# A change to a kernel

A Trainium2 kernel in raw Bass. Each change is traced through the code before it is run; then its result is given, and at the end why.

## The inputs

From the reference program:

~~~python
D_MODEL = 1024
BATCH = 1
SEQ = 256
DEPTH = 1
CHUNK = 64
EXPAND = 2
E_A = EXPAND * D_MODEL // 2
E_B = EXPAND * D_MODEL // 2
A_GROUPS = 8
A_BLOCK = 128
B_GROUPS = 8
CONV_WIDTH = 31
PLE_DIM = 256
NORM_EPS = 1e-6
LN_EPS = 1e-5
N_IN = 3 * E_A + 3 * E_B + 2 * D_MODEL
SPLIT_IDX = [E_A, 2 * E_A, 3 * E_A, 3 * E_A + E_B, 3 * E_A + 2 * E_B,
             3 * E_A + 3 * E_B, 3 * E_A + 3 * E_B + D_MODEL]
HEAD_DIM = 64
N_HEADS_A = 8
N_HEADS_B = 8
D_A = N_HEADS_A * HEAD_DIM
D_B = N_HEADS_B * HEAD_DIM
N_IDX_HEADS = 8
IDX_DIM = 64
D_RNN = 512
N_RNN_BLOCKS = 8
RNN_BLOCK = D_RNN // N_RNN_BLOCKS
CONV_WIDTH_2 = 4
LRU_C = 8.0
D_FF = 4 * D_MODEL
MOBA_BLOCK = 256
MOBA_TOPK = 3
DSA_MAX_TOPK = 256
Q_BLOCK = 128
N_BUCKETS = 32
MAX_DISTANCE = 128
N_BRANCHES = 3
N_ATTN_HEADS = N_HEADS_A + N_HEADS_B
EPS = 1e-6
NEG = -1e30
D_IN = sum(IN_SPLITS)
IN_OFFSETS = tuple(int(o) for o in np.cumsum(IN_SPLITS)[:-1])
_drawn_inputs = setup_inputs
def setup_inputs(seed=0):
    out = dict(first_inputs(seed))
    for name, value in second_inputs(seed + 1).items():
        if name != "x":
            out[name + "_2"] = value
    return out
def setup_inputs(seed=0):
    import zlib
    import numpy as np
    out = dict(_drawn_inputs(seed))
    spreads = {}
    factors = {'b_in': 3.315,
     'a_ln_g': 3.936,
     'a_ln_b': 6.404,
     'b_conv_b': 4.24,
     'b_gn_g': 3.392,
     'b_gn_b': 6.577,
     'ple_norm_g': 9.977,
     'b_r_2': 8.0,
     'b_i_2': 7.289,
     'a_bs': 2.895}
    for name, (base, spread) in spreads.items():
        noise = np.random.default_rng([zlib.crc32(name.encode()), seed]).standard_normal(out[name].shape)
        drawn = base * np.exp(spread * noise) if base else spread * noise
        out[name] = __import__('jax').numpy.asarray(drawn.astype(out[name].dtype))
    for name, factor in factors.items():
        out[name] = (out[name] * factor).astype(out[name].dtype)
    return out
~~~

## The kernel

This version passes the check below. Parts that the changes do not touch are left out, as marked.

~~~python
import numpy as np
import concourse.bass as bass
from concourse import mybir
from contextlib import ExitStack
F32 = mybir.dt.float32
F32R = mybir.dt.float32r
ALU = mybir.AluOpType
ACT = mybir.ActivationFunctionType
P = 128
S = 256
D = 1024
KD = D // P
# ... lines 13 to 19 left out
NT = 4
# ... lines 21 to 23 left out
NEG = -1e30
TAKEN = -3e38
EPS = 1e-6
LN_EPS = 1e-5
IDX_SCALE = (HEADS ** -0.5) * (DH ** -0.5)
UW = 2048
SLOTS = 3
LRU_C = 8.0
C_BIN, C_NORM, C_CONVB, C_GNG, C_GNB, C_PLE, C_FIN, C_MIX = 0, 64, 72, 80, 88, 96, 104, 112
D_MLP, D_CW2, D_CB2, D_BR, D_BI, D_LAM, D_LNG, D_LNB = 0, 8, 24, 28, 32, 36, 40, 48
def plan_units():
# ... lines 35 to 37 left out
    for kind, n in (("v", 4), ("u", 4), ("za", 4), ("zb", 4), ("ga", 4), ("gb", 4), ("pa", 4), ("pb", 4),
                    ("ple", 1), ("out", 4), ("ple2", 1), ("gate", 4), ("qi", 2), ("ki", 1), ("xc", 2),
                    ("yc", 2), ("kb", 2), ("qb", 2), ("vb", 2), ("qa", 2), ("ka", 2), ("va", 2),
                    ("g2", 12), ("pc2", 2), ("pb2", 2), ("pa2", 2), ("wo", 4), ("up", 1)):
# ... lines 42 to 46 left out
FIRST = {}
for _c, (_kind, _j) in enumerate(UNITS):
    if _j == 0:
        FIRST[_kind] = _c
ACT_DRAINS = ("ab", "ag", "v", "u", "za", "zb", "ga", "gb", "up")
DVE_DRAINS = ("pa", "pb", "out", "gate", "qi", "ki", "xc", "yc", "kb", "qb", "vb", "qa", "ka", "va", "g2",
              "pc2", "pb2", "pa2", "wo")
# ... lines 54 to 60 stand in the diff
HEAD_AT = 64
PAIRS = HEADS
ALONE_FROM, ALONE_END = 3, FIRST["gb"]
# ... lines 64 to 67 left out
def shared(c):
    return c < SHARED_END and UNITS[c][0] not in ("ki", "ple", "ple2")
# ... lines 70 to 78 left out
def block_program(nc, I, onehot, causal, scratch, out):
    ctx = ExitStack()
    with ctx:
# ... lines 82 to 89 left out
        b_hi, b_lo = sb("b_hi", [P, KD, S], F32R), sb("b_lo", [P, KD, S], F32R)
        c_hi, c_lo = sb("c_hi", [P, NT, S], F32R), sb("c_lo", [P, NT, S], F32R)
        xT = sb("xT", [P, KD, S])
# ... lines 93 to 101 left out
        sq1 = conv
# ... lines 103 to 112 left out
        sq2 = reg_d[:, 0:UW].rearrange("p (t s) -> p t s", t=KD)
        qi = reg_d[:, 0:1024].rearrange("p (t s) -> p t s", t=NT)
        ki = reg_d[:, 1024:1280]
# ... lines 116 to 150 left out
        rv_sb = reg_s[:, 2060:2444]
# ... lines 152 to 155 left out
        o1024 = sb("o1024", [P, P])
# ... lines 157 to 160 left out
        vec2 = sb("vec2", [P, 56])
        fm = sb("fm", [P, KD])
        r_bc = sb("r_bc", [P, S])
        r8_bc = sb("r8_bc", [P, S])
        r2_bc = sb("r2_bc", [P, S])
        r3_bc = sb("r3_bc", [P, S])
# ... lines 167 to 177 left out
        sp = sb("sp", [P, 8, NT])
# ... lines 179 to 183 left out
        M = [ctx.enter_context(nc.psum_tensor(f"misc{i}", [P, 512], F32)) for i in range(5)]
        names = """loaded0 loaded1 loaded2 ki_loaded x_loaded0 x_loaded1 vec_loaded vec2_loaded early_loaded
# ... lines 186 to 190 left out
            ya_lo yb_hi yb_lo mg_hi mg_lo x1_hi x1_lo sq_ready ms_ready r1_std gate_sig x2_ready
            b2_hi b2_lo sq12 ms2_ready s2_std s3_pre s3_std rb_ready rcol_T rcol_ready gfree dots
            relu_done sc_step bias_rows_T rv_ready heads_ready sq_summed y_mm pool_lo_ready scratch_stored
            bias_loaded0 bias_loaded1 xcc_ready ri_ready ri_act lru_act lru_dve yc_act g_act
# ... lines 195 to 201 stand in the diff
        bias_reloaded = [sems["bias_reloaded0"], sems["bias_reloaded1"]]
        Sm = sems
        block = ctx.enter_context(nc.Block())
# ... lines 205 to 207 left out
        def ring_view(ring, c):
            kind = UNITS[c][0]
            if kind == "ki":
# ... lines 211 to 213 left out
        off2 = {"qa": 0, "ka": 512, "va": 1024, "qb": 1536, "kb": 2048, "vb": 2560, "qi": 3072, "ki": 3584,
# ... lines 215 to 260 left out
        def _(sy):
# ... lines 262 to 264 left out
            def load(c):
# ... lines 266 to 271 left out
                if kind == "ki":
                    dst = slot3(raw, c % SLOTS, KD)
                    for half in range(2):
                        sy.dma_start(dst[:, :, 64 * half:64 * half + 64],
                                     w2[:, :, off2["ki"]:off2["ki"] + 64]).then_inc(Sm["ki_loaded"], 16)
# ... lines 277 to 281 left out
            for c in range(LOOP0):
# ... lines 283 to 307 left out
                if c == FIRST["gate"]:
                    sy.wait_ge(Sm["rv_ready"], 2)
# ... lines 310 to 337 left out
        def _(gp):
            for t, val in ((ident, 0.0), (ones, 1.0), (o128, 1.0 / P), (o1024, 1.0 / D)):
                gp.memset(t[:, :], val).then_inc(Sm["consts"], 1)
            gp.memset(sel_var[:, :, :], 0.0).then_inc(Sm["consts"], 1)
            gp.memset(sel_bc[:, :, :], 0.0).then_inc(Sm["consts"], 1)
            gp.wait_ge(Sm["consts"], 6)
            gp.affine_select(out=ident[:, :], in_=ident[:, :], compare_op=ALU.not_equal, fill=1.0, base=0,
                             pattern=[[-1, P]], channel_multiplier=1).then_inc(Sm["consts"], 1)
            gp.affine_select(out=sel_var[:, :, :], in_=sel_var[:, :, :], compare_op=ALU.not_equal, fill=1.0 / P,
                             base=0, pattern=[[1, NT], [-1, NT]], channel_multiplier=0).then_inc(Sm["consts"], 1)
# ... lines 348 to 354 stand in the diff
                if shared(c):
                    gp.wait_ge(Sm["hi_ready"], c + 1)
                    for w0 in (0, POOL_WORDS) if pool_alone(c) else (POOL_WORDS,):
                        cols = slice(w0, w0 + POOL_WORDS)
                        gp.tensor_tensor(wlo[:, c % SLOTS, cols], raw[:, c % SLOTS, cols],
                                         whi[:, c % SLOTS, cols].bitcast(F32), ALU.subtract
                                         ).then_inc(Sm["pool_lo_ready"], 1)
                if FIRST["out"] + 2 < c <= FIRST["out"] + 5:
                    n = c - FIRST["out"] - 2
                    gp.wait_ge(Sm["sq_ready"], n + 1)
                    if n > 1:
                        gp.wait_ge(Sm["sq_summed"], n - 1)
                    gp.tensor_tensor(sq1[:, 0:2, :], sq1[:, 0:2, :], sq1[:, 2 * n:2 * n + 2, :], ALU.add
# ... lines 368 to 371 left out
                if kind == "ag":
                    gp.wait_ge(Sm["act_drained"], c - 1)
                    a, g = (2 * j) % 3, (2 * j + 1) % 3
                    gp.tensor_tensor(h_pad[:, 2 * j:2 * j + 2, PAD:PAD + S],
                                     tmp[:, a, :].rearrange("p (t s) -> p t s", t=2),
                                     tmp[:, g, :].rearrange("p (t s) -> p t s", t=2), ALU.mult
                                     ).then_inc(Sm["h_ready"], 1)
                elif kind == "za":
                    gp.wait_ge(Sm["act_drained"], c - 1)
# ... lines 381 to 386 stand in the diff
                if h >= 2:
                    gp.wait_ge(Sm["z_ready"], h - 1)
                bt = bias_t[:, (h // 2) % 2, h % 2, :]
                gp.tensor_tensor(bkm[h % 2][:, 0:S], bt, keep[:, 0:S], ALU.add).then_inc(Sm["bkm_ready"], 1)
                gp.tensor_tensor(bkm[h % 2][:, S:S + P], bt[:, P:S], keep[:, S:S + P], ALU.add
                                 ).then_inc(Sm["bkm_ready"], 1)
                if h % 2:
                    pair = h // 2 + 2
                    gp.wait_ge(Sm["bkm_ready"], 2 * (h + 1))
                    load_bias(gp, pair)
            for pair in range(6, 8):
                gp.wait_ge(Sm["z_ready"], 2 * (pair - 1))
                load_bias(gp, pair)
        @block.scalar
        def _(act):
            chain = [0]
            def link(ins):
                chain[0] += 1
                ins.then_inc(Sm["achain"], 1)
                act.wait_ge(Sm["achain"], chain[0])
            act.wait_ge(Sm["consts"], 9)
            act.activation(table_probe[:, :], ones[0:1, 0:1], ACT.Sqrt)
            def hi(c):
                act.wait_ge(loaded[c % SLOTS], 16 * (c // SLOTS + 1))
                if UNITS[c][0] == "ki":
                    act.wait_ge(Sm["ki_loaded"], 32)
                if c >= SLOTS:
                    act.wait_ge(Sm["multiplied"], c - SLOTS + 1)
                act.activation(ring_view(whi, c), ring_view(raw, c), ACT.Copy).then_inc(Sm["hi_ready"], 1)
# ... lines 416 to 420 left out
            act.activation(rstd[:, :], rinv[:, :], ACT.Sqrt).then_inc(Sm["rstd_ready"], 1)
            hi(0)
            for k in range(KD):
                act.wait_ge(Sm["xn_ready"], k + 1)
                act.activation(a_hi[:, k, :], xn[:, k, :], ACT.Copy).then_inc(Sm["in_hi"], 1)
            hi(1)
            def drain_tiles(c, dst, func, col):
                act.wait_ge(Sm["multiplied"], c + 1)
                for n in range(2):
                    ins = act.activation(dst(n), U[c % SLOTS][:, S * n:S * n + S], func,
                                         bias=vec[:, col + n:col + n + 1])
# ... lines 432 to 435 left out
            def take_tmp():
# ... lines 437 to 440 left out
                elif n >= 11:
                    act.wait_ge(Sm["u_gated"], n - 10)
                return n % 3
            def gn_square(b):
                act.wait_ge(Sm["d_ready"], 2 * (b + 1))
                act.activation(gn_sq, conv[:, 4 * b:4 * b + 4, :], ACT.Square).then_inc(Sm["gsq_ready"], 1)
            def gn_std(b):
                act.wait_ge(Sm["gvar_ready"], b + 1)
                act.activation(gs, M[2][0:NT, 0:S], ACT.Sqrt, bias=LN_EPS).then_inc(Sm["gstd_ready"], 1)
            def gn_silu(b):
                act.wait_ge(Sm["hn_ready"], 2 * (b + 1))
                for t in range(4 * b, 4 * b + 4):
                    act.activation(conv[:, t, :], conv[:, t, :], ACT.Silu, bias=vec[:, C_GNB + t:C_GNB + t + 1],
                                   scale=vec[:, C_GNG + t:C_GNG + t + 1]).then_inc(Sm["silu_ready"], 1)
            for c in range(1, FIRST["pa"] + 1):
                kind, j = UNITS[c - 1]
                col = C_BIN + off1[kind] // P + 2 * j
# ... lines 458 to 460 left out
                if kind == "ab":
                    drain_tiles(c - 1, tmp_tile(take_tmp()), ACT.Identity, col)
                elif kind == "ag":
                    drain_tiles(c - 1, tmp_tile(take_tmp()), ACT.Sigmoid, col)
# ... lines 465 to 471 left out
                elif kind == "u":
                    drain_tiles(c - 1, lambda n, j=j: u_act[:, 2 * j + n, :], ACT.Gelu_apprx_tanh, col)
                elif kind == "za":
                    drain_tiles(c - 1, tmp_tile(take_tmp()), ACT.Silu, col)
                elif kind == "zb":
                    if j == 0:
                        act.wait_ge(Sm["wsT_ready"], 2)
                    drain_tiles(c - 1, lambda n, j=j: z_b[:, 2 * j + n, :], ACT.Silu, col)
                elif kind == "ga":
                    act.wait_ge(Sm["ya_lo"], j + 1)
                    drain_tiles(c - 1, lambda n, j=j: gate_a[:, 2 * j + n, :], ACT.Sigmoid, col)
                elif kind == "gb":
                    act.wait_ge(Sm["y_a"], j + 1)
                    drain_tiles(c - 1, lambda n, j=j: gate_b[:, 2 * j + n, :], ACT.Sigmoid, col)
# ... lines 486 to 495 left out
                if c == FIRST["u"] + 1:
                    act.wait_ge(Sm["vvar_ready"], 1)
                    act.activation(rstd[:, :], rinv[:, :], ACT.Sqrt).then_inc(Sm["vstd_ready"], 1)
# ... lines 499 to 511 left out
            hi(c + 3)
            gn_std(1)
            hi(c + 4)
            gn_silu(1)
            act.wait_ge(Sm["multiplied"], FIRST["pa"])
            for b in range(2):
                act.wait_ge(Sm["yb_ready"], 2 * (b + 1))
                act.activation(a_hi[:, 4 * b:4 * b + 4, :], conv[:, 4 * b:4 * b + 4, :], ACT.Copy
                               ).then_inc(Sm["yb_hi"], 1)
            hi(c + 5)
            for j in range(4):
                hi(FIRST["pb"] + 2 + j)
                act.wait_ge(Sm["mg_added"], j + 1)
# ... lines 525 to 530 stand in the diff
                act.wait_ge(Sm["dve_drained"], drained_count(c))
                for k in (2 * j, 2 * j + 1):
                    act.activation(a_hi[:, k, :], xT[:, k, :], ACT.Copy, scale=vec[:, C_PLE + k:C_PLE + k + 1]
# ... lines 534 to 564 stand in the diff
                    act.wait_ge(Sm["sc_step"], 2 * (h - 1))
                act.activation(relu_t[h % 2], M[h % 4][:, 0:384], ACT.Relu).then_inc(Sm["relu_done"], 1)
            def exps(h):
                act.wait_ge(Sm["z_ready"], h + 1)
                for r, cols in ((1, slice(0, S)), (0, slice(S, S + P))):
                    act.activation(z[h % 2][:, cols], z[h % 2][:, cols], ACT.Exp, bias=nmx[:, h, r:r + 1],
                                   accum_out=rs[:, h, r:r + 1]).then_inc(Sm["exp_done"], 1)
            def copy_pT(h):
# ... lines 573 to 575 left out
                act.activation(pT[h % 2], M[2 + h % 2][:, 0:384], ACT.Copy).then_inc(Sm["pT_copied"], 1)
# ... lines 577 to 580 left out
            for c in range(FIRST["qi"] + 1, FIRST["pc2"] + 1):
# ... lines 582 to 590 left out
                if c == LRU_AT + 1:
                    for t in range(NT):
                        act.wait_ge(Sm["ri_ready"], t + 1)
                        act.activation(lru_r[:, t, :], M[t][:, 0:S], ACT.Sigmoid, bias=vec2[:, D_BR + t:D_BR + t + 1])
                        act.activation(lru_i[:, t, :], M[t][:, S:2 * S], ACT.Sigmoid,
                                       bias=vec2[:, D_BI + t:D_BI + t + 1]).then_inc(Sm["ri_act"], 1)
                if c == LRU_AT + 2:
                    for t in range(NT):
                        col = sp[:, 7, t:t + 1]
                        if t == 0:
                            act.wait_ge(Sm["ri_act"], NT)
                            act.wait_ge(Sm["lam_ready"], 1)
# ... lines 603 to 605 left out
                if c == LRU_AT + 3:
                    act.wait_ge(Sm["lru_dve"], 1)
                    act.activation(lru_b, lru_b, ACT.Sqrt, scale=-1.0).then_inc(Sm["lru_act"], 1)
                if c == LRU_AT + 5:
                    act.wait_ge(Sm["lru_dve"], 4)
                    act.activation(c_hi[:, :, :], lru_a, ACT.Copy).then_inc(Sm["yc_hi"], 1)
# ... lines 612 to 618 left out
                t, odd = divmod(c - HEAD_AT, 2)
# ... lines 620 to 628 left out
            for j in range(6):
                if j < 4:
                    hi(FIRST["pc2"] + 3 + j)
                if j >= 4:
                    for half in range(2):
                        n = 2 * (j - 4) + half
                        act.wait_ge(Sm["mg_added"], 4 + n + 1)
                        act.activation(b_hi[:, 2 * n:2 * n + 2, :], merged[:, 2 * n:2 * n + 2, :], ACT.Copy,
                                       scale=0.5).then_inc(Sm["m2_hi"], 1)
# ... lines 638 to 660 left out
            def hi_at(slot, count_loaded, count_mult):
                act.wait_ge(loaded[slot], count_loaded)
                act.wait_ge(Sm["multiplied"], count_mult)
                act.activation(whi[:, slot, :], raw[:, slot, :], ACT.Copy).then_inc(Sm["hi_ready"], 1)
            def loop_body(i, last=False):
                for q in range(PAIRS_A_TURN):
                    for half in range(2):
# ... lines 668 to 671 left out
                        if half == 1:
# ... lines 673 to 678 left out
                            act.activation(b_hi[:, b:b + 2, :], tmp[:, 1, :].rearrange("p (t s) -> p t s", t=2),
                                           ACT.Copy).then_inc(Sm["h_hi"], 1)
# ... lines 681 to 684 left out
            for r in range(NR):
# ... lines 686 to 689 left out
                act.activation(rstd[:, r:r + 1], rinv[:, r:r + 1], ACT.Sqrt).then_inc(Sm["fin_std"], 1)
        @block.vector
        def _(ve):
            chain = [0]
            def link(ins):
                chain[0] += 1
                ins.then_inc(Sm["vchain"], 1)
                ve.wait_ge(Sm["vchain"], chain[0])
            def col(t, n):
                return t[:, n:n + 1]
            def lo(c):
                if pool_alone(c):
                    return
                ve.wait_ge(Sm["hi_ready"], c + 1)
                dst, src, part = ring_view(wlo, c), ring_view(raw, c), ring_view(whi, c)
                if shared(c):
                    dst, src, part = (ap[:, 0:UW - POOL_WORDS] for ap in (dst, src, part))
                ve.tensor_tensor(dst, src, part.bitcast(F32), ALU.subtract).then_inc(Sm["lo_ready"], 1)
            def split_lo(dst, src, part, done):
                ve.tensor_tensor(dst, src, part.bitcast(F32), ALU.subtract).then_inc(Sm[done], 1)
# ... lines 710 to 713 left out
            ve.reciprocal(rinv[:, :], rinv[:, :]).then_inc(Sm["rinv_ready"], 1)
# ... lines 715 to 738 left out
            ve.tensor_copy(vec2[:, :], M[4][:, 384:440]).then_inc(Sm["vecs_ready"], 1)
# ... lines 740 to 743 left out
            def conv_taps(n):
                for _ in range(n):
# ... lines 746 to 756 left out
                    if k == 0:
                        ve.wait_ge(Sm["h_ready"], pair + 2)
                        ve.tensor_scalar(dst, h_pad[:, t, 0:S], col(w_conv, t), col(vec, C_CONVB + t),
                                         ALU.mult, ALU.add).then_inc(Sm["tap"], 1)
                    else:
                        ve.scalar_tensor_tensor(dst, h_pad[:, t, k:k + S], col(w_conv, k * KD + t), acc,
                                                ALU.mult, ALU.add).then_inc(Sm["tap"], 1)
            def gn_center(b):
                for h in range(2):
                    ve.wait_ge(Sm["conv_mean"], 2 * b + h + 1)
                    tiles = conv[:, 4 * b + 2 * h:4 * b + 2 * h + 2, :]
                    ve.tensor_tensor(tiles, tiles, two(M[h][:, :]), ALU.subtract).then_inc(Sm["d_ready"], 1)
            def gn_recip(b):
                ve.wait_ge(Sm["gstd_ready"], b + 1)
                ve.reciprocal(gr, gs).then_inc(Sm["grcp_ready"], 1)
# ... lines 772 to 783 left out
            for c in range(1, FIRST["pa"] + 1):
# ... lines 785 to 793 left out
                if c == 4:
                    for b in range(4):
                        ve.wait_ge(Sm["xT_raw"], b + 1)
                        ve.tensor_copy(xT[:, 2 * b:2 * b + 2, :], two(M[b][:, :])).then_inc(Sm["xT_raw_ready"], 1)
# ... lines 798 to 806 left out
                if kind == "v" and j == 3:
# ... lines 808 to 811 left out
                    ve.reciprocal(rinv[:, :], rinv[:, :]).then_inc(Sm["vvar_ready"], 1)
                if kind == "u" and j == 1:
                    ve.wait_ge(Sm["vstd_ready"], 1)
                    for r in range(NR):
                        ve.tensor_scalar(v_rows[:, r, :], v_rows[:, r, :], mv[:, r, 0:1], rstd[:, r:r + 1],
                                         ALU.subtract, ALU.mult).then_inc(Sm["vn_ready"], 1)
                if kind == "za":
# ... lines 819 to 821 left out
                    for g in (2 * j, 2 * j + 1):
                        ve.scalar_tensor_tensor(mix[:, g, :].rearrange("p (b i) -> p b i", b=NR),
# ... lines 824 to 826 left out
                                                ).then_inc(Sm["mix_ready"], 1)
                    ve.wait_ge(Sm["mix_ready"], 2 * (j + 1))
                    ve.wait_ge(Sm["u_gated"], j + 1)
# ... lines 830 to 871 left out
            for j in range(4):
                c = FIRST["pb"] + j
                lo(c + 2)
# ... lines 875 to 880 left out
                ve.tensor_tensor(tiles, tiles, two(tmp[:, j % 3, :]), ALU.add).then_inc(Sm["mg_added"], 1)
                ve.wait_ge(Sm["mg_hi"], j + 1)
                split_lo(b_lo[:, 2 * j:2 * j + 2, :], tiles, b_hi[:, 2 * j:2 * j + 2, :], "mg_lo")
            ve.wait_ge(Sm["late_loaded"], 16 * 7)
# ... lines 885 to 894 stand in the diff
                ve.wait_ge(Sm["multiplied"], c + 1)
                tiles = xT[:, 2 * j:2 * j + 2, :]
                if j == 0:
                    ve.wait_ge(Sm["xT_raw_ready"], 4)
                ve.tensor_tensor(tiles, tiles, two(U[c % SLOTS][:, :]), ALU.add).then_inc(Sm["dve_drained"], 1)
                for k in (2 * j, 2 * j + 1):
                    ve.wait_ge(Sm["x1_hi"], k + 1)
# ... lines 902 to 925 stand in the diff
                ve.wait_ge(Sm["multiplied"], c + 1)
                if j == 3:
# ... lines 928 to 953 stand in the diff
            bc8 = r8_bc[:, :].rearrange("p (a s) -> p a s", a=1).to_broadcast([P, 2, S])
            def score_step(h):
                ve.wait_ge(Sm["relu_done"], h + 1)
                for r, cols in ((1, slice(0, S)), (0, slice(S, S + P))):
# ... lines 958 to 960 left out
                    else:
                        ve.wait_ge(Sm["sc_step"], 2 * h - (r == 1))
                        ve.scalar_tensor_tensor(score[:, cols], relu_t[h % 2][:, cols], wi[:, r, h:h + 1],
                                                score[:, cols], ALU.mult, ALU.add).then_inc(Sm["sc_step"], 1)
# ... lines 965 to 976 left out
            def logits(h):
# ... lines 978 to 988 left out
                for r, cols, b in ((1, slice(0, S), b1), (0, slice(S, S + P), b0)):
                    ve.tensor_tensor_reduce(out=z[h % 2][:, cols], in0=M[h % 2][:, cols], in1=b, scale=1.0,
                                            scalar=-3.4e38, op0=ALU.add, op1=ALU.max, accum_out=mx[:, h, r:r + 1]
                                            ).then_inc(Sm["mx_ready"], 1)
                ve.wait_ge(Sm["mx_ready"], 2 * (h + 1))
# ... lines 994 to 1003 left out
            for c in range(FIRST["qi"] + 1, FIRST["pc2"] + 1):
# ... lines 1005 to 1007 left out
                if kind == "qi":
                    drain(d, qi[:, 2 * j:2 * j + 2, :], bc)
                elif kind == "ki":
# ... lines 1011 to 1014 left out
                    ve.tensor_tensor(ki, U[d % SLOTS][:, 0:S], r_bc[:, :], ALU.mult).then_inc(Sm["rcol_ready"], 1)
# ... lines 1016 to 1031 left out
                elif kind in ("vb", "va"):
# ... lines 1033 to 1038 left out
                elif kind == "g2":
                    if j >= 3:
                        ve.wait_ge(Sm["g_act"], j - 2)
                    elif j == 0:
# ... lines 1043 to 1048 stand in the diff
                if IDX_AT < c <= IDX_AT + 4:
                    for h in (2 * (c - IDX_AT - 1), 2 * (c - IDX_AT - 1) + 1):
                        score_step(h)
                if c == IDX_AT + 4:
                    for r, cols in ((1, slice(0, S)), (0, slice(S, S + P))):
                        ve.wait_ge(Sm["sc_step"], 16)
                        ve.wait_ge(Sm["late_loaded"], 16 * 7)
                        ve.scalar_tensor_tensor(score[:, cols], score[:, cols], IDX_SCALE, causal_sb[:, cols],
                                                ALU.mult, ALU.add).then_inc(Sm["sc_step"], 1)
                if kind == "xc" and j == 1:
                    ve.wait_ge(Sm["xcc_ready"], 1)
                    ve.wait_ge(Sm["dve_drained"], drained_count(d))
                    for k in range(TAPS2):
                        for t in range(NT):
# ... lines 1063 to 1066 left out
                            else:
                                ve.wait_ge(Sm["xcc_ready"], NT * (k - 1) + t + 2)
                                ve.scalar_tensor_tensor(xcc[:, t, :], xc[:, t, k:k + S],
                                                        col(vec2, D_CW2 + NT * k + t), xcc[:, t, :], ALU.mult,
                                                        ALU.add).then_inc(Sm["xcc_ready"], 1)
                if TOP_AT <= c < TOP_AT + 4:
                    top_rounds(KEEP // 8 // 4)
                if c == TOP_AT + 4:
                    ve.wait_ge(Sm["km_step"], 4 * (KEEP // 8))
                    ve.tensor_scalar(keep, score, -2e38, NEG, ALU.is_gt, ALU.mult).then_inc(Sm["km_ready"], 2)
# ... lines 1077 to 1096 left out
                t, odd = divmod(c - HEAD_AT, 2)
# ... lines 1098 to 1118 left out
                    dst = tiles if kind == "pc2" else two(tmp[:, half, :])
# ... lines 1120 to 1149 left out
            for j in range(4):
# ... lines 1151 to 1153 left out
                if j == 0:
                    ve.wait_ge(Sm["x3_ready"], KD)
                ve.tensor_tensor(tiles, tiles, two(U[c % SLOTS][:, :]), ALU.add).then_inc(Sm["dve_drained"], 1)
# ... lines 1157 to 1167 left out
            ve.reciprocal(rr[:, 0, :], rinv[:, :]).then_inc(Sm["r4_ready"], 1)
# ... lines 1169 to 1204 left out
            for r in range(NR):
                ve.wait_ge(Sm["fin_ssq"], r + 1)
                link(ve.tensor_scalar(rinv[:, r:r + 1], ssq[:, r:r + 1], 1.0 / D, EPS, ALU.mult, ALU.add))
                ve.reciprocal(rinv[:, r:r + 1], rinv[:, r:r + 1]).then_inc(Sm["fin_inv"], 1)
# ... lines 1209 to 1214 left out
        def _(pe):
# ... lines 1216 to 1250 left out
            def arriving(units, h, l, arrive, early=6, between=None):
                def tile_products(c, k):
                    hs, ls = slot3w(whi, c % SLOTS, KD), slot3w(wlo, c % SLOTS, KD)
                    for n in range(2):
                        dst, cols = U[c % SLOTS][:, S * n:S * n + S], slice(P * n, P * n + P)
                        pe.matmul(dst, hs[:, k, cols], h[:, k, :], start=k == 0 and n == 0, stop=False,
                                  skip_group_check=True)
                        pe.matmul(dst, ls[:, k, cols], h[:, k, :], start=False, stop=False, skip_group_check=True)
                        arrive(k, 1)
                        ins = pe.matmul(dst, hs[:, k, cols], l[:, k, :], start=False, stop=k == KD - 1,
                                        skip_group_check=True)
                    return ins
                for c in units:
                    begin(c)
                    for k in range(early):
                        arrive(k, 0)
                        tile_products(c, k)
                if between is not None:
                    between()
                for c in units:
                    for k in range(early, KD):
                        arrive(k, 0)
                        ins = tile_products(c, k)
                    ins.then_inc(Sm["multiplied"], 1)
            def arrival(hi_done, lo_done, tiles_each=1, before=0):
                def arrive(k, part):
                    pe.wait_ge(Sm[lo_done if part else hi_done], before + k // tiles_each + 1)
                return arrive
# ... lines 1279 to 1305 left out
            def conv_mean(b):
                pe.wait_ge(Sm["tap"], TAPS * NT * (b + 1))
                if b == 0:
                    pe.wait_ge(Sm["mix_ready"], KD)
# ... lines 1310 to 1377 left out
            columns(FIRST["pa"] + 1, b_hi, b_lo)
            conv_bc(1)
            columns(FIRST["pa"] + 2, b_hi, b_lo)
            columns(FIRST["pa"] + 3, b_hi, b_lo)
# ... lines 1382 to 1387 left out
                    ins = product(M[bank + n // 2][:, S * (n % 2):S * (n % 2) + S],
                                  weights(c % SLOTS, 2, P * n, P * n + P), tiles(c_hi, c_lo), 2)
                ins.then_inc(Sm["multiplied"], 1)
# ... lines 1391 to 1401 stand in the diff
            per_layer(FIRST["ple2"], 2)
            def mean_square():
                pe.wait_ge(Sm["sq_summed"], 3)
                pe.wait_ge(Sm["rv_ready"], 2)
                for k in range(2):
                    ins = pe.matmul(M[4][:, 0:S], o1024[:, :], sq1[:, k, :], start=k == 0, stop=k == 1)
                ins.then_inc(Sm["ms_ready"], 1)
# ... lines 1409 to 1423 stand in the diff
                    pe.wait_ge(Sm["relu_done"], 2 * (pair - 1))
                banks = [M[(2 * pair) % 4], M[(2 * pair + 1) % 4]]
                for bank, q in zip(banks, halves):
                    pe.matmul(bank[:, 0:S], qi[q, pair, P:S], ki[q, :], start=True, stop=True)
                for bank, q in zip(banks, halves):
                    pe.matmul(bank[:, S:S + P], qi[q, pair, 0:P], ki[q, 0:P], start=True, stop=True
# ... lines 1430 to 1464 left out
            def attention(c):
                t, odd = divmod(c - HEAD_AT, 2)
                if not odd:
                    if 1 <= t <= PAIRS:
                        probs_T(t - 1)
                    if 0 <= t < PAIRS:
# ... lines 1471 to 1477 stand in the diff
                elif kind == "ki":
                    begin(c)
                    product(U[c % SLOTS][:, 0:S], weights(c % SLOTS, KD, 0, P), tiles(b_hi, b_lo), KD)
                    for r in range(NR):
                        ins = product(U[c % SLOTS][:, S + HEADS * r:S + HEADS * r + HEADS], row_tiles(b_hi, b_lo, r),
                                      weights(c % SLOTS, KD, P, P + HEADS), KD)
# ... lines 1484 to 1490 stand in the diff
                        ins = pe.matmul(M[3][:, r:r + 1], r_bc[0:1, P * r:P * r + P], ones[0:1, 0:1], start=True,
                                        stop=True)
                    ins.then_inc(Sm["rcol_T"], 1)
                if IDX_AT <= c < IDX_AT + 4:
                    if c == IDX_AT:
                        pe.wait_ge(Sm["dve_drained"], drained_count(FIRST["ki"]))
# ... lines 1497 to 1610 left out
~~~

## The check

Each version is built for the chip and then run in the instruction-level simulator with its race detector on. The run must end, and the outputs must be finite and agree with the reference within bounds. A version can fail by a data race, a semaphore race, a deadlock, NaN or inf, wrong values, a read of memory that it has not written, or a refusal by the build. The simulator fills memory that was never written with NaN and refuses most reads of bytes that still belong to an earlier tile.

## Change 1, to the kernel above

~~~diff
--- before.py
+++ after.py
@@ -54,7 +54,7 @@
 TAPS_A_STEP = 9
 GN_AT = 22
 POOL_WORDS = 1024
-SHARED_END = 64
+SHARED_END = 28
 IDX_AT = 54
 TOP_AT = 58
 LRU_AT = 58
@@ -195,7 +195,7 @@
             km_ready bkm_ready s_mm z_ready exp_done p_ready t_mm pT_copied pv_mm o_hi o_lo yc_hi
             yc_lo m2_hi m2_lo x4_hi x4_lo x4T x4_copied r4_ssq r4_ready sq_up h_hi h_lo fin_y
             fin_ssq fin_inv fin_std fin_out stored bias_reloaded0 bias_reloaded1 mg_added km_step
-            mx_ready x3_ready u_gated mix_ready lam_abs lam_exp lam_ready""".split()
+            mx_ready x3_ready u_gated mix_ready sq1_done sq2_done sq1_summed sq2_summed s2_ready r2_done lam_abs lam_exp lam_ready""".split()
         sems = {n: sem(n) for n in names}
         loaded = [sems["loaded0"], sems["loaded1"], sems["loaded2"]]
         bias_loaded = [sems["bias_loaded0"], sems["bias_loaded1"]]
@@ -348,7 +348,7 @@
             gp.affine_select(out=sel_bc[:, :, :], in_=sel_bc[:, :, :], compare_op=ALU.not_equal, fill=1.0, base=0,
                              pattern=[[-1, NT], [0, P]], channel_multiplier=1).then_inc(Sm["consts"], 1)
             gp.memset(h_pad[:, :, 0:PAD], 0.0).then_inc(Sm["h_ready"], 1)
-            for c in range(SHARED_END):
+            for c in range(FIRST["gate"] + 1):
                 if c == FIRST["pa"] + 4:
                     gp.wait_ge(Sm["yb_ready"], 4)
                     gp.memset(w_gates, 0.0).then_inc(Sm["gfree"], 1)
@@ -381,6 +381,17 @@
                     gp.tensor_tensor(u_act[:, 2 * j:2 * j + 2, :], u_act[:, 2 * j:2 * j + 2, :],
                                      tmp[:, (8 + j) % 3, :].rearrange("p (t s) -> p t s", t=2), ALU.mult
                                      ).then_inc(Sm["u_gated"], 1)
+            for n in range(1, 4):
+                gp.wait_ge(Sm["sq1_done"], n + 1)
+                if n > 1:
+                    gp.wait_ge(Sm["sq1_summed"], n - 1)
+                gp.tensor_tensor(sq1[:, 0:2, :], sq1[:, 0:2, :], sq1[:, 2 * n:2 * n + 2, :], ALU.add
+                                 ).then_inc(Sm["sq1_summed"], 1)
+                gp.wait_ge(Sm["sq2_done"], n + 1)
+                if n > 1:
+                    gp.wait_ge(Sm["sq2_summed"], n - 1)
+                gp.tensor_tensor(sq2[:, 0:2, :], sq2[:, 0:2, :], sq2[:, 2 * n:2 * n + 2, :], ALU.add
+                                 ).then_inc(Sm["sq2_summed"], 1)
             gp.wait_ge(Sm["km_ready"], 2)
             for h in range(HEADS):
                 wait_bias(gp, h // 2)
@@ -525,6 +536,8 @@
                 act.activation(b_hi[:, 2 * j:2 * j + 2, :], merged[:, 2 * j:2 * j + 2, :], ACT.Copy
                                ).then_inc(Sm["mg_hi"], 1)
             hi(FIRST["out"] + 1)
+            act.wait_ge(Sm["lam_abs"], 1)
+            act.activation(sp[:, 1, :], sp[:, 0, :], ACT.Exp, scale=-1.0).then_inc(Sm["lam_exp"], 1)
             for j in range(4):
                 c = FIRST["out"] + j
                 hi(c + 2)
@@ -534,31 +547,32 @@
                                    ).then_inc(Sm["x1_hi"], 1)
                 act.activation(sq1[:, 2 * j:2 * j + 2, :], xT[:, 2 * j:2 * j + 2, :], ACT.Square
                                ).then_inc(Sm["sq_ready"], 1)
-            act.wait_ge(Sm["lam_abs"], 1)
-            act.activation(sp[:, 1, :], sp[:, 0, :], ACT.Exp, scale=-1.0).then_inc(Sm["lam_exp"], 1)
             hi(FIRST["gate"] + 1)
+            hi(FIRST["gate"] + 2)
             act.wait_ge(Sm["ms_ready"], 1)
             act.activation(r3_bc[:, :], M[4][:, 0:S], ACT.Sqrt, bias=EPS).then_inc(Sm["r1_std"], 1)
+            def gated_hi(j):
+                for k in (2 * j, 2 * j + 1):
+                    act.activation(b_hi[:, k, :], xT[:, k, :], ACT.Copy, scale=fm[:, k:k + 1]
+                                   ).then_inc(Sm["b2_hi"], 1)
             for j in range(4):
                 c = FIRST["gate"] + j
                 act.wait_ge(Sm["dve_drained"], drained_count(c))
                 act.activation(tmp[:, j % 3, :], tmp[:, j % 3, :], ACT.Sigmoid).then_inc(Sm["gate_sig"], 1)
+                hi(c + 3)
+                act.wait_ge(Sm["x2_ready"], j + 1)
                 if j < 3:
-                    hi(c + 2)
-                act.wait_ge(Sm["x2_ready"], j + 1)
-                for k in (2 * j, 2 * j + 1):
-                    act.activation(b_hi[:, k, :], xT[:, k, :], ACT.Copy, scale=fm[:, k:k + 1]
-                                   ).then_inc(Sm["b2_hi"], 1)
-                act.activation(sq1[:, 2 * j:2 * j + 2, :], xT[:, 2 * j:2 * j + 2, :], ACT.Square)
+                    gated_hi(j)
+                act.activation(sq1[:, 2 * j:2 * j + 2, :], xT[:, 2 * j:2 * j + 2, :], ACT.Square
+                               ).then_inc(Sm["sq1_done"], 1)
                 for k in (2 * j, 2 * j + 1):
                     ins = act.activation(sq2[:, k, :], xT[:, k, :], ACT.Square, scale=vec[:, C_FIN + k:C_FIN + k + 1])
-                ins.then_inc(Sm["sq12"], 1)
-            hi(FIRST["qi"] + 1)
-            hi(FIRST["qi"] + 2)
+                ins.then_inc(Sm["sq2_done"], 1)
+            gated_hi(3)
             act.wait_ge(Sm["ms2_ready"], 1)
-            act.activation(r3_bc[:, :], M[4][:, 0:S], ACT.Sqrt, bias=EPS).then_inc(Sm["s2_std"], 1)
+            act.activation(r2_bc[:, :], M[4][:, 0:S], ACT.Sqrt, bias=EPS).then_inc(Sm["s2_std"], 1)
             act.wait_ge(Sm["s3_pre"], 1)
-            act.activation(r3_bc[:, :], r8_bc[:, :], ACT.Sqrt, bias=EPS).then_inc(Sm["s3_std"], 1)
+            act.activation(r3_bc[:, :], r8_bc[:, :], ACT.Sqrt).then_inc(Sm["s3_std"], 1)
             def relus(h):
                 act.wait_ge(Sm["dots"], h + 1)
                 if h >= 2:
@@ -885,10 +899,25 @@
             ve.tensor_copy(heads_sb.rearrange("b (h a) -> b h a", a=COPIES),
                            relb_sb.rearrange("b (h a) -> b h a", a=1).to_broadcast([32, 2 * HEADS, COPIES])
                            ).then_inc(Sm["heads_ready"], 1)
+            lam = vec2[:, D_LAM:D_LAM + NT]
+            ve.scalar_tensor_tensor(sp[:, 0, :], lam, -1.0, lam, ALU.mult, ALU.max).then_inc(Sm["lam_abs"], 1)
             lo(FIRST["out"] + 1)
-            ve.wait_ge(Sm["bias_rows_T"], 1)
-            ve.tensor_copy(rv_sb[:, 0:S], M[4][:, 0:S]).then_inc(Sm["rv_ready"], 1)
-            ve.memset(rv_sb[:, S:384], NEG).then_inc(Sm["rv_ready"], 1)
+            def log_first():
+                ve.wait_ge(Sm["lam_exp"], 1)
+                link(ve.tensor_scalar(sp[:, 2, :], sp[:, 1, :], 2.0, None, ALU.add))
+                link(ve.reciprocal(sp[:, 3, :], sp[:, 2, :]))
+                link(ve.tensor_tensor(sp[:, 2, :], sp[:, 1, :], sp[:, 3, :], ALU.mult))
+                link(ve.tensor_tensor(sp[:, 3, :], sp[:, 2, :], sp[:, 2, :], ALU.mult))
+                link(ve.tensor_scalar(sp[:, 4, :], sp[:, 3, :], 1.0 / 15, 1.0 / 13, ALU.mult, ALU.add))
+            def log_terms(*odds):
+                for odd in odds:
+                    link(ve.tensor_tensor(sp[:, 4, :], sp[:, 4, :], sp[:, 3, :], ALU.mult))
+                    link(ve.tensor_scalar(sp[:, 4, :], sp[:, 4, :], 1.0 / odd, None, ALU.add))
+            def log_last():
+                link(ve.scalar_tensor_tensor(sp[:, 4, :], sp[:, 4, :], 2.0, sp[:, 2, :], ALU.mult, ALU.mult))
+                link(ve.tensor_scalar(sp[:, 5, :], lam, -1.0, 0.0, ALU.mult, ALU.max))
+                link(ve.tensor_tensor(sp[:, 6, :], sp[:, 4, :], sp[:, 5, :], ALU.add))
+                ve.tensor_scalar(sp[:, 7, :], sp[:, 6, :], -LRU_C, None, ALU.mult).then_inc(Sm["lam_ready"], 1)
             for j in range(4):
                 c = FIRST["out"] + j
                 lo(c + 2)
@@ -902,24 +931,26 @@
                     ve.scalar_tensor_tensor(a_lo[:, k, :], xT[:, k, :], col(vec, C_PLE + k),
                                             a_hi[:, k, :].bitcast(F32), ALU.mult, ALU.subtract
                                             ).then_inc(Sm["x1_lo"], 1)
-            lam = vec2[:, D_LAM:D_LAM + NT]
-            ve.scalar_tensor_tensor(sp[:, 0, :], lam, -1.0, lam, ALU.mult, ALU.max).then_inc(Sm["lam_abs"], 1)
-            ve.wait_ge(Sm["lam_exp"], 1)
-            link(ve.tensor_scalar(sp[:, 2, :], sp[:, 1, :], 2.0, None, ALU.add))
-            link(ve.reciprocal(sp[:, 3, :], sp[:, 2, :]))
-            link(ve.tensor_tensor(sp[:, 2, :], sp[:, 1, :], sp[:, 3, :], ALU.mult))
-            link(ve.tensor_tensor(sp[:, 3, :], sp[:, 2, :], sp[:, 2, :], ALU.mult))
-            link(ve.tensor_scalar(sp[:, 4, :], sp[:, 3, :], 1.0 / 15, 1.0 / 13, ALU.mult, ALU.add))
-            for odd in (11, 9, 7, 5, 3, 1):
-                link(ve.tensor_tensor(sp[:, 4, :], sp[:, 4, :], sp[:, 3, :], ALU.mult))
-                link(ve.tensor_scalar(sp[:, 4, :], sp[:, 4, :], 1.0 / odd, None, ALU.add))
-            link(ve.scalar_tensor_tensor(sp[:, 4, :], sp[:, 4, :], 2.0, sp[:, 2, :], ALU.mult, ALU.mult))
-            link(ve.tensor_scalar(sp[:, 5, :], lam, -1.0, 0.0, ALU.mult, ALU.max))
-            link(ve.tensor_tensor(sp[:, 6, :], sp[:, 4, :], sp[:, 5, :], ALU.add))
-            ve.tensor_scalar(sp[:, 7, :], sp[:, 6, :], -LRU_C, None, ALU.mult).then_inc(Sm["lam_ready"], 1)
+                if j == 0:
+                    log_first()
+                    log_terms(11)
+                    ve.wait_ge(Sm["bias_rows_T"], 1)
+                    ve.tensor_copy(rv_sb[:, 0:S], M[4][:, 0:S]).then_inc(Sm["rv_ready"], 1)
+                    ve.memset(rv_sb[:, S:384], NEG).then_inc(Sm["rv_ready"], 1)
+                elif j == 1:
+                    log_terms(9, 7, 5)
+                elif j == 2:
+                    log_terms(3, 1)
+                    log_last()
             lo(FIRST["gate"] + 1)
             ve.wait_ge(Sm["r1_std"], 1)
             link(ve.reciprocal(r_bc[:, :], r3_bc[:, :]))
+            def gated_lo(j):
+                for k in (2 * j, 2 * j + 1):
+                    ve.wait_ge(Sm["b2_hi"], k + 1)
+                    ve.scalar_tensor_tensor(b_lo[:, k, :], xT[:, k, :], col(fm, k),
+                                            b_hi[:, k, :].bitcast(F32), ALU.mult, ALU.subtract
+                                            ).then_inc(Sm["b2_lo"], 1)
             for j in range(4):
                 c = FIRST["gate"] + j
                 bc = r_bc[:, :].rearrange("p (a s) -> p a s", a=1).to_broadcast([P, 2, S])
@@ -928,26 +959,20 @@
                     ve.wait_ge(Sm["x2_ready"], 1)
                 ve.tensor_tensor(two(tmp[:, j % 3, :]), two(U[c % SLOTS][:, :]), bc, ALU.mult
                                  ).then_inc(Sm["dve_drained"], 1)
+                if j:
+                    gated_lo(j - 1)
+                lo(c + 2)
                 ve.wait_ge(Sm["gate_sig"], j + 1)
                 link(ve.tensor_tensor(tmp[:, j % 3, :], tmp[:, j % 3, :], M[j][:, :], ALU.mult))
                 tiles = xT[:, 2 * j:2 * j + 2, :]
                 ve.tensor_tensor(tiles, tiles, two(tmp[:, j % 3, :]), ALU.add).then_inc(Sm["x2_ready"], 1)
-                if j < 3:
-                    lo(c + 2)
-                for k in (2 * j, 2 * j + 1):
-                    ve.wait_ge(Sm["b2_hi"], k + 1)
-                    ve.scalar_tensor_tensor(b_lo[:, k, :], xT[:, k, :], col(fm, k),
-                                            b_hi[:, k, :].bitcast(F32), ALU.mult, ALU.subtract
-                                            ).then_inc(Sm["b2_lo"], 1)
-            lo(FIRST["qi"] + 1)
+            gated_lo(3)
             lo(FIRST["qi"] + 2)
-            ve.wait_ge(Sm["s2_std"], 1)
-            link(ve.reciprocal(r2_bc[:, :], r3_bc[:, :]))
-            link(ve.tensor_tensor(r8_bc[:, :], M[0][:, 0:S], r2_bc[:, :], ALU.mult))
-            ve.tensor_tensor(r8_bc[:, :], r8_bc[:, :], r2_bc[:, :], ALU.mult).then_inc(Sm["s3_pre"], 1)
+            ve.wait_ge(Sm["ms2_ready"], 1)
+            link(ve.tensor_scalar(r8_bc[:, :], M[4][:, 0:S], EPS, EPS * EPS, ALU.mult, ALU.add))
+            ve.tensor_tensor(r8_bc[:, :], M[0][:, 0:S], r8_bc[:, :], ALU.add).then_inc(Sm["s3_pre"], 1)
             ve.wait_ge(Sm["s3_std"], 1)
-            link(ve.reciprocal(r_bc[:, :], r3_bc[:, :]))
-            ve.tensor_tensor(r_bc[:, :], r_bc[:, :], r2_bc[:, :], ALU.mult).then_inc(Sm["rb_ready"], 1)
+            ve.reciprocal(r_bc[:, :], r3_bc[:, :]).then_inc(Sm["rb_ready"], 1)
             ve.wait_ge(Sm["rb_ready"], 1)
             link(ve.tensor_scalar(r8_bc[:, :], r_bc[:, :], DH ** -0.5, None, ALU.mult))
             bc = r_bc[:, :].rearrange("p (a s) -> p a s", a=1).to_broadcast([P, 2, S])
@@ -1043,6 +1068,8 @@
                         ve.wait_ge(Sm["yc_act"], 2)
                     drain(d, two(tmp[:, j % 3, :]), bc)
                 if kind == "qi" and j == 1:
+                    ve.wait_ge(Sm["s2_std"], 1)
+                    link(ve.reciprocal(r2_bc[:, :], r2_bc[:, :]))
                     for k in range(KD):
                         ve.scalar_tensor_tensor(xT[:, k, :], xT[:, k, :], col(vec, C_FIN + k), r2_bc[:, :],
                                                 ALU.mult, ALU.mult).then_inc(Sm["x3_ready"], 1)
@@ -1391,11 +1418,11 @@
             pe.wait_ge(Sm["pT_lo"], 1)
             pe.wait_ge(Sm["hn_ready"], 4)
             per_layer(FIRST["ple"], 0)
+            arriving([FIRST["out"]], b_hi, b_lo, arrival("mg_hi", "mg_lo", 2))
             pe.wait_ge(Sm["late_loaded"], 16 * 7)
             pe.wait_ge(Sm["heads_ready"], 1)
             pe.matmul(M[4][:, 0:S], heads_sb, onehot_sb[:, 0:S], start=True, stop=True
                       ).then_inc(Sm["bias_rows_T"], 1)
-            arriving([FIRST["out"]], b_hi, b_lo, arrival("mg_hi", "mg_lo", 2))
             for j in range(1, 4):
                 columns(FIRST["out"] + j, b_hi, b_lo)
             pe.wait_ge(Sm["gstd_ready"], 2)
@@ -1409,15 +1436,15 @@
             arriving([FIRST["gate"]], a_hi, a_lo, arrival("x1_hi", "x1_lo"), between=mean_square)
             for j in range(1, 4):
                 columns(FIRST["gate"] + j, a_hi, a_lo)
-            pe.wait_ge(Sm["r1_std"], 1)
-            for j in range(4):
+            def mean_squares():
+                pe.wait_ge(Sm["r1_std"], 1)
                 pe.wait_ge(Sm["x2_ready"], 1)
-                pe.wait_ge(Sm["sq12"], j + 1)
-                for dst, sq in ((M[4], sq1), (M[0], sq2)):
-                    for k in (2 * j, 2 * j + 1):
-                        ins = pe.matmul(dst[:, 0:S], o1024[:, :], sq[:, k, :], start=k == 0, stop=k == KD - 1)
-            ins.then_inc(Sm["ms2_ready"], 1)
-            pe.wait_ge(Sm["b2_lo"], KD)
+                for dst, sq, summed in ((M[4], sq1, "sq1_summed"), (M[0], sq2, "sq2_summed")):
+                    pe.wait_ge(Sm[summed], 3)
+                    for k in range(2):
+                        ins = pe.matmul(dst[:, 0:S], o1024[:, :], sq[:, k, :], start=k == 0, stop=k == 1)
+                ins.then_inc(Sm["ms2_ready"], 1)
+            arriving([FIRST["qi"], FIRST["qi"] + 1], b_hi, b_lo, arrival("b2_hi", "b2_lo"), between=mean_squares)
             halves = [slice(0, DH), slice(DH, 2 * DH)]
             def dots(pair):
                 if pair >= 2:
@@ -1471,7 +1498,7 @@
                         scores(t)
                 elif 1 <= t <= PAIRS:
                     values(t - 1)
-            for c in range(FIRST["qi"], FIRST["pc2"]):
+            for c in range(FIRST["ki"], FIRST["pc2"]):
                 kind, j = UNITS[c]
                 if kind in ("vb", "va"):
                     rows_out(c, b_hi, b_lo)
@@ -1484,7 +1511,7 @@
                     ins.then_inc(Sm["multiplied"], 1)
                 else:
                     columns(c, b_hi, b_lo)
-                if c == FIRST["qi"] + 1:
+                if c == FIRST["ki"]:
                     pe.wait_ge(Sm["rb_ready"], 1)
                     pe.wait_ge(Sm["x2_ready"], 4)
                     for r in range(NR):
~~~

### Trace

1. The diff in order.
 - `SHARED_END` goes from 64 to 28. Four used semaphores are added (`sq1_done`, `sq2_done`, `sq1_summed`, `sq2_summed`), plus unused `s2_ready` and `r2_done`.
 - The Pool loop ends after `FIRST["gate"]`, and Pool sums `sq1` and `sq2` afterwards.
 - ACT: `lam_exp` moves before the out loop. The `hi` calls shift, `gated_hi` is added, `Sqrt` of `M[4]` goes to `r2_bc`, and the last `Sqrt` loses its bias.
 - DVE: the `sp` chain is spread over the out loop and `rv_sb` moves to j=0. `gated_lo` is added, the `r8_bc` formula is new, and the `r2_bc` reciprocal moves to the qi drain.
 - PE: the bias matmul follows `arriving([out])`. The qi units use `arriving`, `mean_squares` uses sums, and `rcol_T` moves after ki.

2. Unit numbers. With eight ab/ag units first, FIRST gives v 8, u 12, za 16, zb 20, ga 24, gb 28, pa 32, pb 36, ple 40, out 41, ple2 45, gate 46, qi 50, ki 52. `SHARED_END` 28 therefore equals `ALONE_END`. Does the shortened Pool loop lose work? The printed branch `FIRST["out"] + 2 < c <= FIRST["out"] + 5` needs c = 44, 45, 46, and `range(47)` supplies them. `shared(c)` is false from 28, so DVE's `lo` takes full width there. The helpers that turn this into counts are left out.

3. Does the moved `lam` work deadlock? ACT runs `hi(42)`, then waits for `lam_abs` 1. DVE issues `lam_abs` before `lo(42)`, after waits on `mg_hi` (earlier in ACT's stream) and `late_loaded`, which DVE already awaited there. `lam_exp` follows and DVE needs it at j=0. Each dependent `sp` step on DVE but the last is inside `link`. The terms run 11, then 9, 7, 5, then 3, 1: the old list. This closes.

4. Bias rows. PE finishes unit 41, then writes `M[4]` and raises `bias_rows_T`. DVE at j=0 has passed `multiplied` 42, waits for `bias_rows_T`, and raises `rv_ready` twice. `mean_square` waits for `rv_ready` 2 before rewriting `M[4]`. SP waits for `rv_ready` 2 at unit 46; DVE reaches it needing only units up to 43. No cycle appears.

5. Order of `hi`. The out loop gives 43, 44, 45, 46, then 47 and 48, and the gate loop `hi(c + 3)` gives 49, 50, 51, 52. No unit is skipped or doubled.
 - `hi(48)` needs `multiplied` 46, met by ple2 before the gate products.
 - `hi(49)` needs 47, met since gate 46 is drained. `hi(52)` needs 50, met by gate 49.
 - DVE's `lo` calls give 47, then 48, 49, 50, 51 in the loop, and 52 after it.

6. Gate loop by hand.
 - j=0: DVE drains 46 and runs `lo(48)`, whose `hi` preceded the loop. ACT applies Sigmoid and runs `hi(49)`. DVE raises `x2_ready` 1, and ACT runs `gated_hi(0)`.
 - j=1: DVE drains 47, then `gated_lo(0)` waits for `b2_hi` 1 and 2, which ACT gives without needing DVE's j=1 work. `lo(49)` has its `hi`.
 - j=3: `gated_lo(2)` needs `b2_hi` 6. ACT got there through `hi(51)`, whose raw slot 0 is freed by `lo(48)`. ACT's `hi(52)` reuses slot 1, freed by `lo(49)` at j=1. The exact SP waits are left out.
 - Last: ACT squares, then `gated_hi(3)`; DVE runs `gated_lo(3)`. The waits close.

7. PE. Can `arriving([50, 51])` block? Its six early tiles need `b2_lo` 6, made by `gated_lo(2)`, which needs only `multiplied` 50. Unit 51 needs `lo(51)`, next on DVE. `mean_squares` needs `sq1_summed` 3 and `sq2_summed` 3, which need ACT's fourth squares, raised before `gated_hi(3)`. Tiles 6 and 7 then await `b2_hi` and `b2_lo` up to 8, replacing the removed `b2_lo` wait. U and M banks are separate tensors, so the open groups are not cleared by the `M[4]` and `M[0]` starts.

8. Pool sums. n=1 waits for done 2, n=2 for done 3 and summed 1, n=3 for done 4 and summed 2. Tiles 0:2 are ordered by the summed waits. The old `sq1` readers finished before `ms_ready`, which ACT awaited. The qi drain overwrites `sq2` bytes in `reg_d`, but only after `rb_ready`, hence after `ms2_ready`. Pool touches only SBUF here.

9. Formula. Before: r2 / sqrt(M0·r2² + eps), with r2² = 1/(M4 + eps). That equals 1/sqrt(M0 + eps·M4 + eps²). The new code builds M4·EPS + EPS·EPS, adds `M[0]`, takes the root without bias, and takes the reciprocal. The values agree. `tensor_tensor` has one PSUM input, which is legal. `r2_bc` holds the root until `s2_std` is awaited and its linked reciprocal runs before the x3 products.

10. Who touches `M[4]` after `ms2_ready`? ACT runs `act.activation(r2_bc[:, :], M[4][:, 0:S], ACT.Sqrt, bias=EPS)`. DVE runs `link(ve.tensor_scalar(r8_bc[:, :], M[4][:, 0:S], EPS, EPS * EPS, ALU.mult, ALU.add))`. DVE formerly awaited `s2_std`; now only `ms2_ready` precedes both reads. The Trainium skill's PSUM page counts two engines reading one bank and quadrant at once as a collision on the chip. Two reads leave no byte order to violate in simulated values, and the Trainium skill does not say whether the simulator's detector reports read against read. This stays an open risk. No write races them: later PE use of `M[4]` follows `rb_ready`, after `s3_std`, which ACT issues after its read.

11. `rcol_T` after ki. It awaits `rb_ready` and `x2_ready` 4, so `M[3]` has been read. DVE drains qi without it and reaches ki later. `lo(52)` precedes DVE's `ms2_ready` wait, so PE can run ki. `r3_bc` is rewritten only after `s3_pre`, when DVE's earlier read is done. `x3` overwrites `xT` after `b2_hi` 8 and `ms2_ready`, so ACT's reads are complete.

12. Weighing. Slot rotation, sums, arithmetic and moved waits close on the printed lines. The riskiest new access is DVE's read of `M[4]` beside ACT's. `ms2_ready` orders both after PE's write, but nothing orders them with each other. A bank conflict report is the main alternative; otherwise the forecast is a pass, held moderately.

Verdict before the run: it passes the check (chance of passing: 60 in 100).

### Result

The version failed with a data race.

~~~text
PsumBankConflict: PSUM bank conflict (core 0): Activation READ(misc4) and the earlier DVE READ(misc4) both use PSUM bank 7, partitions 0-31, and nothing orders them: the earlier instruction is DVE instruction #437 and engine Activation is only synchronized with DVE instructions through #433.
Prior Instruction I-2315 : DVE TensorScalarPtr wait:S[ms2_ready]>=1 out=[dt.float32@s_r8_bc_set:[[256, 128], [1, 256]]] in=[dt.float32@misc4_set:[[512, 128], [1, 256]], 0.000001, 0.000000000001] op0=AluOpType.mult reverse0=False op1=AluOpType.add reverse1=False apply_transpose=False is_tensor_scalar_addr=False is_scalar_tensor_tensor=False is_tensor_tensor_scan=False negate_second_output=False  update:S[vchain]++1
Current Instruction I-959 : ACT Activation wait:S[ms2_ready]>=1 out=[dt.float32@s_r2_bc_set:[[256, 128], [1, 256]]] in=[dt.float32@misc4_set:[[512, 128], [1, 256]], 0.000001, 1, 0] func=ActivationFunctionType.Sqrt  update:S[s2_std]++1
~~~

## Trying a fix

Step 10 already found this. The message is its open risk: DVE instruction #437, the TensorScalarPtr making `r8_bc`, and ACT's `Sqrt` into `r2_bc` both read misc4 after only `ms2_ready`, while Activation is synchronized with DVE through #433. DVE needs its former wait for `s2_std`, which ACT's read raises.

~~~diff
--- before.py
+++ after.py
@@ -969,5 +969,5 @@
             gated_lo(3)
             lo(FIRST["qi"] + 2)
-            ve.wait_ge(Sm["ms2_ready"], 1)
+            ve.wait_ge(Sm["s2_std"], 1)
             link(ve.tensor_scalar(r8_bc[:, :], M[4][:, 0:S], EPS, EPS * EPS, ALU.mult, ALU.add))
             ve.tensor_tensor(r8_bc[:, :], M[0][:, 0:S], r8_bc[:, :], ALU.add).then_inc(Sm["s3_pre"], 1)
~~~

`s2_std` is raised by ACT's read of `M[4]`, which itself waits for `ms2_ready`, so DVE's reads of `M[4]` and `M[0]` follow both that read and PE's writes. ACT raises it before waiting for `s3_pre`, so no cycle appears, and no count changes. The later wait for `s2_std` is merely met already. The remaining risk is a second fault hidden behind this one, perhaps in left-out slot or bank waits; a pass is likelier. Chance of passing: 80 in 100.

The patched version passed the check.

The run confirms the order that DVE's wait for `s2_std` supplies; it did not test the change on a chip, as the patched version was not run on one. The patch cures the fault. It gives up the overlap of DVE's first `r8_bc` step with ACT's root into `r2_bc`, which the change had opened. The later wait for `s2_std` in the qi branch is now redundant but harmless.

## Why change 1 failed

The deciding rule, from the message and the Trainium skill's PSUM page, is that two engines' accesses to one bank and quadrant need an order between them, reads included. A wait by both readers on the producer gives none.

Before the change DVE waited for `s2_std` and took its value from `r3_bc`, so ACT alone read `M[4]` there.

On a chip the page reports `PSUM_COLLISION` and mostly wrong data for overlapping ScalarE and VectorE reads.

The trace in hindsight. Step 10 reached the exact pair and then let it go: "Two reads leave no byte order to violate in simulated values". It leaned on byte order, although the rule it had just cited is about the bank. The printed code settled that no order stood between the two reads: the diff removes DVE's `ve.wait_ge(Sm["s2_std"], 1)` from that place, and it reappears only in the qi branch.

Step 10 called this certain lack of order "an open risk", and step 12 carried the error on by ranking a bank conflict as only "the main alternative" and forecasting a pass. The algebra of step 9 holds, and the patched version keeps it.

To carry over. When a change makes a second engine read a PSUM bank after the same producer semaphore as the first, look for an order between the two readers, by a wait of one on the other or through a chain of waits. A shared wait on the producer does not order them, and two unordered reads by different engines in one bank and quadrant are a conflict.
